# A change to a kernel

A Trainium2 kernel in raw Bass. Each change is traced through the code before it is run; then its result is given, and at the end why.

## The inputs

From the reference program:

~~~python
D_MODEL = 1024
BATCH = 1
SEQ = 2048
DEPTH = 1
DEC_BATCH = 8
DEC_SEQ = 8
PAST_LEN = 16384
PAGE_SIZE = 128
D_MIX = D_MODEL
HEAD_DIM = 64
W_CONV = D_MIX // 4
W_GMLP = D_MIX // 2
W_POOL = D_MIX - W_CONV - W_GMLP
N_GMLP_HEADS = W_GMLP // HEAD_DIM
POOL_WINDOWS = (2, 4, 8, 16)
N_POOL_GROUPS = len(POOL_WINDOWS)
POOL_GROUP_DIM = W_POOL // N_POOL_GROUPS
CONV_WIDTH = 3
CONV_BUF = CONV_WIDTH - 1
POOL_BUF = max(POOL_WINDOWS) - 1
CHUNK = 128
D_FF = 4 * D_MODEL
D_IN_PROJ = 3 * W_CONV + 2 * W_GMLP + W_POOL
DEEPNORM_ALPHA = (2.0 * DEPTH) ** 0.25
DEEPNORM_BETA = (8.0 * DEPTH) ** -0.25
LN_EPS = 1e-5
kernel_name = "hymba_conv_gmlp_pool_deepnorm_adaln_step"
_drawn_inputs = setup_inputs
def setup_inputs(seed: int = 0) -> dict:
    key = jax.random.key(seed)
    ks = jax.random.split(key, 24)
    def nrm(k, shape, scale=1.0):
        return jax.random.normal(k, shape, jnp.float32) * scale
    return {
        "x_prompt": nrm(ks[0], (BATCH, SEQ, D_MODEL)),
        "x_sample": nrm(ks[1], (DEC_BATCH, DEC_SEQ, D_MODEL)),
        "c_prompt": nrm(ks[2], (BATCH, D_MODEL)),
        "c_sample": nrm(ks[3], (DEC_BATCH, D_MODEL)),
        "state_conv": nrm(ks[4], (DEPTH, DEC_BATCH, CONV_BUF, W_CONV)),
        "state_pool": nrm(ks[5], (DEPTH, DEC_BATCH, POOL_BUF, W_POOL)),
        "w_ada": nrm(ks[6], (DEPTH, D_MODEL, 6 * D_MODEL), 0.5 * D_MODEL ** -0.5),
        "b_ada": nrm(ks[7], (DEPTH, 6 * D_MODEL), 0.01),
        "w_in": nrm(ks[8], (DEPTH, D_MODEL, D_IN_PROJ), D_MODEL ** -0.5),
        "conv_w": nrm(ks[9], (DEPTH, CONV_WIDTH, W_CONV), CONV_WIDTH ** -0.5),
        "sgu_g": 1.0 + nrm(ks[10], (DEPTH, W_GMLP), 0.1),
        "sgu_b": nrm(ks[11], (DEPTH, W_GMLP), 0.01),
        "w_s": nrm(ks[12], (DEPTH, N_GMLP_HEADS, CHUNK, CHUNK), CHUNK ** -0.5),
        "b_s": 1.0 + nrm(ks[13], (DEPTH, N_GMLP_HEADS, CHUNK), 0.1),
        "pool_w": nrm(ks[14], (DEPTH, N_POOL_GROUPS, POOL_GROUP_DIM, POOL_GROUP_DIM), POOL_GROUP_DIM ** -0.5),
        "pool_scale": 1.0 + nrm(ks[15], (DEPTH, W_POOL), 0.1),
        "w_out": nrm(ks[16], (DEPTH, D_MIX, D_MODEL), DEEPNORM_BETA * D_MIX ** -0.5),
        "ln1_g": 1.0 + nrm(ks[17], (DEPTH, D_MODEL), 0.1),
        "ln1_b": nrm(ks[18], (DEPTH, D_MODEL), 0.01),
        "w_up": nrm(ks[19], (DEPTH, D_MODEL, D_FF), D_MODEL ** -0.5),
        "w_down": nrm(ks[20], (DEPTH, D_FF, D_MODEL), DEEPNORM_BETA * D_FF ** -0.5),
        "ln2_g": 1.0 + nrm(ks[21], (DEPTH, D_MODEL), 0.1),
        "ln2_b": nrm(ks[22], (DEPTH, D_MODEL), 0.01),
    }
def setup_inputs(seed=0):
    import zlib
    import numpy as np
    out = dict(_drawn_inputs(seed))
    spreads = {}
    factors = {'b_ada': 3.207,
     'sgu_b': 5.525,
     'b_s': 4.395,
     'pool_scale': 8.0,
     'ln1_b': 5.796,
     'ln2_b': 5.699}
    for name, (base, spread) in spreads.items():
        noise = np.random.default_rng([zlib.crc32(name.encode()), seed]).standard_normal(out[name].shape)
        drawn = base * np.exp(spread * noise) if base else spread * noise
        out[name] = __import__('jax').numpy.asarray(drawn.astype(out[name].dtype))
    for name, factor in factors.items():
        out[name] = (out[name] * factor).astype(out[name].dtype)
    return out
~~~

## The kernel

This version passes the check below. Parts that the changes do not touch are left out, as marked.

~~~python
from contextlib import ExitStack
import concourse.bass as bass
from concourse import mybir
F32 = mybir.dt.float32
F32R = mybir.dt.float32r
I32 = mybir.dt.int32
ACT = mybir.ActivationFunctionType
ALU = mybir.AluOpType
P = 128
D = 1024
KD = D // P
SEQ = 2048
GT = 512
SUPERS = SEQ // GT
NB, DT = 8, 8
ST = NB * DT
W_CONV, W_GMLP, W_POOL = 256, 512, 256
FF = 4 * D
HEADS = 8
HALF = D // 2
COL_B, COL_C, COL_X = 0, W_CONV, 2 * W_CONV
COL_U = 3 * W_CONV
COL_V = COL_U + W_GMLP
# ... lines 24 to 29 left out
SH1, SC1, G1, SH2, SC2, G2 = range(6)
SLOTS = 4
RAW = 3
MIX_SLABS = 24
SLAB_FM, SLAB_O = 4, 16
MLP0 = SUPERS * MIX_SLABS
BLOCKS = 8
ALL_BLOCKS = SUPERS * BLOCKS
LAST = ALL_BLOCKS - 1
LAST_GROUP = LAST // BLOCKS * BLOCKS
# ... lines 40 to 43 left out
FACTOR_B = [B11, T2, T3, B21, B22, T1, T4]
Q = GT // 2
A21 = S1
def mlp_order():
    out = [("U", 0, i) for i in range(4)]
    for b in range(1, ALL_BLOCKS):
        K, U = [("K", b - 1, j) for j in range(PRODUCTS)], [("U", b, i) for i in range(4)]
# ... lines 51 to 83 left out
N_FM = 12
# ... lines 85 to 90 left out
V_BANK = [4, 5, 6, 7, 3]
N_ADA = 24
ADA_COLS = 6 * D // N_ADA
ADA_FIRST = 2 * D // ADA_COLS
# ... lines 95 to 123 left out
def fm_bank(f, nt, first):
    return 2 * (f % 2) if nt == 5 or first else f % 4
# ... lines 126 to 137 left out
def up_reads(f):
    first = 4 * LAST_GROUP
    return f if f <= first else first + 2 * (f - first)
FINAL_STEPS = [(t, h, f) for fs in (range(3), range(3, 4)) for t in (3, 4) for h in range(2) for f in fs]
# ... lines 142 to 148 stand in the diff
    F = [("F", n) for n in range(N_FM)]
    S01, S23 = ("S", [0, 1], 0 if nt == 4 else 1), ("S", [2, 3], 2 if nt == 4 else 3)
    if nt == 5:
        S4 = ("S", [4], 0)
        a = [S4, F[0]] if vector else [F[0], S4]
        a += [F[1], S01, F[2], S23, F[3], F[4]]
    elif vector or first:
        a = [F[0], F[1], S01, F[2], S23, F[3], F[4]]
    else:
# ... lines 158 to 174 stand in the diff
                         y_prompt, y_sample, o_conv_p, o_pool_p, o_conv_s, o_pool_s, o_v_s,
                         mod_rows, x_norm, w_mix):
    ctx = ExitStack()
    with ctx:
# ... lines 179 to 181 left out
        def sem(name):
            return ctx.enter_context(nc.semaphore(name))
# ... lines 184 to 198 left out
        wsT = at("mixer", "wsT", [P, HEADS, P])
        wsS = at("mixer", "wsS", [P, HEADS, ST])
        pwT = at("mixer", "pwT", [P, 2, 2, P], F32R)
        gate_tab = at("mixer", "gate_tab", [P, 4, P])
        g1row = at("mixer", "g1row", [P, D])
        xs = at("mixer", "xs", [P, 2, D])
# ... lines 205 to 207 left out
        more_sums = at("mlp", "more_sums", [P, 2, D])
        rows = at("mlp", "rows", [P, 3, D])
        G2_ROW, LN_G, LN_B = range(3)
        W = sb("w_hilo", [P, SLOTS, 2, D], F32R)
        raw = sb("w_raw", [P, RAW, D])
        hA = sb("hA", [P, 2, KD, GT + ST], F32R)
        mix0 = (nc.sbuf_base + 31) // 32 * 32
        sb("mix_place", [P, 2 * KD * (GT + ST)])
        mix = nc.alloc_sbuf_tensor_at("mix", [P, 2, KD, GT + ST], F32R, offset=mix0)
        hid_a = nc.alloc_sbuf_tensor_at("hid_a", [P, 2, 2, PRODUCTS, Q], F32R, offset=mix0)
# ... lines 218 to 224 stand in the diff
        ident = sb("ident", [P, P])
        modT = sb("modT", [P, 6 * KD, 1 + NB])
        scale2 = sb("scale2", [P, KD, 1 + NB])
        bias2 = sb("bias2", [P, KD, 1 + NB])
        gs = sb("gs", [P, D])
        htmp = sb("htmp", [P, 2, GT + ST])
# ... lines 231 to 244 left out
        ps = ctx.enter_context(nc.psum_tensor("ps", [P, 8, 512], F32))
# ... lines 246 to 283 left out
        ada_T = sem("ada_T")
        ada_rows_in = [sem(f"ada_rows_in{i}") for i in range(2)]
        ada_out = [sem(f"ada_out{i}") for i in range(2)]
        s_biasT = sem("s_biasT")
        s_sel = sem("s_sel")
# ... lines 289 to 294 stand in the diff
        xs_split = sem("xs_split")
        xs_tr = sem("xs_tr")
        s_silu = sem("s_silu")
        s_prepe = sem("s_prepe")
        s_prep = sem("s_prep")
        s_pool0 = sem("s_pool0")
        s_pret = sem("s_pret")
        bias_in = sem("bias_in")
        bias_done = sem("bias_done")
        bias_kept = sem("bias_kept")
        s_chain = sem("s_chain")
# ... lines 306 to 316 left out
        x_tmp = sem("x_tmp")
        x_split = sem("x_split")
# ... lines 319 to 408 left out
        def _(sp):
            def ada_weights(u):
                if u >= 6:
                    sp.wait_ge(ada_mm, 4 * (u - 5 if u < ADA_FIRST else u - 1))
                sp.dma_start(ada_buffer(u), w_ada_v[:, :, ada_col(u):ada_col(u) + ADA_COLS]
                             ).then_inc(ada_in[u % 8], 16)
# ... lines 415 to 422 left out
            def ada_rows_out(u):
                if is_gate(u):
                    sp.wait_ge(ada_T, u + 1)
                    sp.dma_start(mod_rows[:, ada_col(u):ada_col(u) + ADA_COLS], ada_rows(u)
                                 ).then_inc(ada_out[u // 2 % 2], 16)
            def ada_piece(u):
                ada_weights(u)
# ... lines 430 to 434 left out
            sp.dma_start(c_rows[1:1 + NB, :], c_sample).then_inc(s_c, 16)
            tables = [b_ada[0].rearrange("(q p) -> q p", p=P), ln1_g[0].rearrange("(q p) -> q p", p=P),
# ... lines 437 to 462 stand in the diff
                    sp.wait_ge(lo_done, g - RAW + 1)
                if g < MLP0:
                    n = g % MIX_SLABS
                    if n < SLAB_FM:
                        src, k = w_in_v[:, 2 * n:2 * n + 2, COL_V:COL_V + W_GMLP], 2
                    elif n < SLAB_O:
                        col = FM_COLS[n - SLAB_FM]
                        src, k = w_in_v[:, :, col:col + P], KD
                    else:
                        h, pair = (n - SLAB_O) // 4, O_PAIRS[(n - SLAB_O) % 4]
                        src, k = w_out_v[:, pair[0]:pair[0] + 2, HALF * h:HALF * h + HALF], 2
                    dst = raw[:, slot, :].rearrange("p (k n) -> p k n", k=k)
                else:
                    kind, b, i = MLP_ORDER[g - MLP0]
                    k, B = b % BLOCKS, FACTOR_B[i] if kind == "K" else None
                    dst = raw[:, slot, :]
                    if kind == "U":
                        dst = dst.rearrange("p (k n) -> p k n", k=KD)
                        src = w_up_v[:, :, P * (4 * k + i):P * (4 * k + i) + P]
                    elif kind == "P":
                        src = w_down_v[:, 4 * k + i, :]
                    elif B >= T1:
                        src = w_mix[B - T1, k]
                    else:
                        dst = dst.rearrange("p (q n) -> p q n", q=2)
                        col = HALF if B == B22 else 0
                        src = w_pair_v[:, k, :, 0 if B == B11 else 1, col:col + HALF]
                sp.dma_start(dst, src).then_inc(raw_loaded[slot], 16)
                if g < MLP0:
                    weight_mix(g)
# ... lines 493 to 495 left out
            def weight_mix(g):
# ... lines 497 to 504 left out
                for c, (after, buf) in enumerate(MIX_JOBS):
                    turn = [x for _, x in MIX_JOBS[0:c]].count(buf)
                    b, q, cols = mix_view(c)
                    if g == after:
# ... lines 509 to 512 left out
                        else:
                            sp.wait_ge(ada_tr, N_ADA)
# ... lines 515 to 518 left out
            def stage(e, t):
                if t >= 2 or e > 1:
                    sp.wait_ge(xt_tr, 4 * (e - 1) + t - 1)
                if e < SUPERS:
                    src = x_prompt[0, e * GT + P * t:e * GT + P * t + P, :]
                else:
                    src = n_rows(0, t)
                sp.dma_start(xs[:, t % 2, :], src).then_inc(stage_in[t % 2], 16)
# ... lines 527 to 530 left out
            def load_gs(which):
                for b in range(NB):
                    sp.dma_start(gs[DT * b:DT * b + DT, :],
                                 bcast(mod_rows[1 + b, which * D:which * D + D], DT)).then_inc(gs_loaded, 16)
# ... lines 535 to 541 left out
            def store_y(s, t):
                if s < SUPERS - 1:
                    sp.wait_ge(y_ready, 4 * s + t + 1)
                elif t >= 2:
# ... lines 546 to 550 left out
                else:
                    dst = y_sample.rearrange("b t d -> (b t) d")
                sp.dma_start(dst, xt[0:rows_of(t), t, :]).then_inc(y_stored[t], 16)
# ... lines 554 to 575 stand in the diff
            slab(6)
            sp.wait_ge(x_split, 8)
# ... lines 578 to 585 stand in the diff
                if f and len(u) > 1:
                    ada_piece(u[1])
                if f == 6:
                    stage(1, 0)
                    stage(1, 1)
            for u in range(N_ADA - 3, N_ADA):
                ada_rows_out(u)
            sp.wait_ge(ada_mm, 4 * N_ADA)
            load_residual(0)
            stage(1, 2)
            slab(21)
            for i in range(2):
                sp.wait_ge(ada_out[i], 16 * (N_ADA - ADA_FIRST) // 4)
            sp.dma_start(g1row[:, :], bcast(mod_rows[0, G1 * D:G1 * D + D], P)).then_inc(g1_loaded, 16)
            stage(1, 3)
            slab(22)
            slab(23)
# ... lines 603 to 608 stand in the diff
                        sp.wait_ge(n_stored, 64 * s)
                        load_residual(s)
                    if n == 7 and s == SUPERS - 1:
                        sp.wait_ge(xt_tr, 4 * s)
                        for i in range(2):
                            sp.wait_ge(mix_stored[i], 16 * [x for _, x in MIX_JOBS].count(i))
# ... lines 615 to 698 left out
        def _(pool):
            count = [0]
            def step(ins):
                count[0] += 1
                ins.then_inc(s_pool0, 1)
                pool.wait_ge(s_pool0, count[0])
            step(pool.memset(siluT[:, :, :], 0.0))
            step(pool.memset(gs[:, 2 * ADA_COLS:], 0.0))
            step(pool.memset(ident[:, :], 0.0))
            pool.affine_select(out=ident[:, :], in_=ident[:, :], compare_op=ALU.not_equal, fill=1.0,
# ... lines 709 to 715 stand in the diff
                q, c = 64 * (g % 2), g // 2
                step(pool.memset(invw[q:q + 64, c:c + 1], 1.0 / w))
                step(pool.memset(invtab[q:q + 64, c, :], 1.0 / w))
                for t in range(w - 1):
                    step(pool.memset(invtab[q:q + 64, c, t:t + 1], 1.0 / (t + 1)))
            def lo_part(g):
                pool.wait_ge(hi_done, g + 1)
                for half in range(2):
                    cols = slice(HALF * half, HALF * half + HALF)
                    ins = pool.tensor_tensor(W[:, g % SLOTS, 1, cols], raw[:, g % RAW, cols],
                                             W[:, g % SLOTS, 0, cols], ALU.subtract)
# ... lines 727 to 742 stand in the diff
                    cols = slice(HALF * half, HALF * half + HALF)
                    a = acc[:, t, cols]
                    ins = pool.tensor_tensor(a, a, rows[:, G2_ROW, cols], ALU.mult)
                ins.then_inc(acc_gated, 1)
            def weight_mix(c, buf):
                pool.wait_ge(mix_in[buf], 32 * ([x for _, x in MIX_JOBS[0:c]].count(buf) + 1))
                b11, b12, b21, b22 = (mix_buf[buf][:, Q * k:Q * k + Q] for k in range(4))
                step(pool.tensor_tensor(b11, b12, b11, ALU.subtract))
                step(pool.tensor_tensor(b12, b22, b12, ALU.subtract))
                step(pool.tensor_tensor(b22, b22, b11, ALU.subtract))
                pool.tensor_tensor(b21, b21, b22, ALU.subtract).then_inc(mix_made, 1)
            def end_rows(t, n):
# ... lines 755 to 758 left out
                for half in range(2):
                    cols = slice(HALF * half, HALF * half + HALF)
                    pool.tensor_tensor(x[:, cols], x[:, cols], rows[0:rows_of(t), LN_G, cols], ALU.mult
                                       ).then_inc(y_scaled, 1)
                pool.wait_ge(y_scaled, 2 * n)
                for half in range(2):
                    cols = slice(HALF * half, HALF * half + HALF)
                    ins = pool.tensor_tensor(x[:, cols], x[:, cols], rows[0:rows_of(t), LN_B, cols], ALU.add)
# ... lines 767 to 769 left out
            for s in range(SUPERS - 1):
                b = BLOCKS * s + BLOCKS
                gate_after[SLAB["U", b + 1, 0]] = [(s, 3), (s, 2)]
# ... lines 773 to 778 stand in the diff
                for s, t in gate_after.get(g, []):
                    if (s, t) == (0, 3):
# ... lines 781 to 785 left out
        def _(act):
# ... lines 787 to 789 left out
            def hi_part(g, free=True):
                if g >= N_SLABS:
                    return
                act.wait_ge(raw_loaded[g % RAW], (g // RAW + 1) * 16)
                if free:
                    act.wait_ge(slab_used, g - SLOTS + 1)
                act.activation(W[:, g % SLOTS, 0, :], raw[:, g % RAW, :], ACT.Copy).then_inc(hi_done, 1)
# ... lines 797 to 799 left out
            def ada_turned(u):
                act.wait_ge(ada_tr, u + 1)
                bank = 1 + 2 * (u % 2)
                if is_gate(u):
                    act.activation(ada_rows(u), ps[0:1 + NB, bank, 0:ADA_COLS], ACT.Copy).then_inc(ada_T, 1)
# ... lines 805 to 808 left out
                for q in range(2):
                    ins = act.activation(modT[:, k + q, :], ps[:, bank, (1 + NB) * q:(1 + NB) * (q + 1)],
                                         ACT.Identity, bias=biasT[:, k + q:k + q + 1])
                ins.then_inc(ada_T, 1)
            def x0_affine(k):
                act.wait_ge(x0_tr, k + 1)
                act.wait_ge(ada_T, 2 * (k // 2) + 2)
                if k >= 2:
                    act.wait_ge(x_split, k - 1)
                act.activation(htmp[:, k % 2, 0:GT], ps[:, 2 * (k % 2), :], ACT.Identity,
                               bias=modT[:, SH1 * KD + k, 0:1], scale=modT[:, SC1 * KD + k, 0:1]
                               ).then_inc(x_tmp, 1)
            def x_affine(e, t):
                act.wait_ge(xt_tr, 4 * (e - 1) + t + 1)
                if e == SUPERS and t == 0:
                    act.wait_ge(s_mod2, 1)
                for half in range(2):
                    for q in range(4):
                        k = 4 * half + q
                        tile = ps[:, set_banks(e, t)[half], P * q:P * q + P]
                        if e < SUPERS:
                            shift, scale = modT[:, SH1 * KD + k, 0:1], modT[:, SC1 * KD + k, 0:1]
                        else:
                            shift, scale = bias2[:, k, 0:1], scale2[:, k, 0:1]
                        ins = act.activation(tile, tile, ACT.Identity, bias=shift, scale=scale)
                    ins.then_inc(x_tmp, 1)
            def v_normal(s, t, count):
                act.wait_ge(v_stats, count)
                act.activation(v_place(t, tiles_of(s)), ps[0:rows_of(t), V_BANK[t], :], ACT.Identity,
                               bias=ln_now[2][0:rows_of(t), t:t + 1],
                               scale=ln_now[1][0:rows_of(t), t:t + 1]).then_inc(v_norm, 1)
            def o_normal(s, t):
                act.wait_ge(o_stats, s + 1)
                act.activation(xt[:, t, :], xt[:, t, :], ACT.Identity, bias=ln_end[2][:, t:t + 1],
                               scale=ln_end[1][:, t:t + 1]).then_inc(xn_act, 1)
# ... lines 844 to 869 left out
            def high_sample(f):
                act.activation(sample_hid(f, 0), htmp[:, f % 2, GT:], ACT.Copy).then_inc(sample_hi, 1)
# ... lines 872 to 887 left out
            def n_features(e, k):
# ... lines 889 to 894 left out
                act.activation(hA[:, 0, k, 0:GT], x, ACT.Copy).then_inc(n_high, 1)
            def end_normal(t, count):
                act.wait_ge(e_stats, count)
                r = rows_of(t)
                act.activation(xt[0:r, t, :], xt[0:r, t, :], ACT.Identity, bias=ln_end[2][0:r, t:t + 1],
                               scale=ln_end[1][0:r, t:t + 1]).then_inc(e_norm, 1)
            ada_sums(0)
            hi_part(0, free=False)
            ada_sums(1)
            for n in range(4):
                ada_turned(2 * n)
                ada_turned(2 * n + 1)
# ... lines 907 to 915 stand in the diff
                    if n == 3:
                        if s:
                            o_normal(s - 1, 0)
# ... lines 919 to 934 stand in the diff
                    if n in (16, 17, 18, 19) and nt == 5:
                        x_affine(s + 1, n - 16)
# ... lines 937 to 974 left out
        def _(pe):
# ... lines 976 to 979 left out
            def ada_product(u):
                pe.wait_ge(ada_in[u % 8], 16 * (u // 8 + 1))
                if u >= 2:
                    pe.wait_ge(ada_T, u - 1)
                if u in (ADA_FIRST, ADA_FIRST + 1):
                    pe.wait_ge(xs_split, 1)
                buf = ada_buffer(u)
                for k in range(KD):
                    q = 32 * (k % 4)
                    ins = pe.matmul(ps[q:q + 32, 1 + 2 * (u % 2), 0:ADA_COLS], siluT[:, k, :], buf[:, k, :],
                                    start=(k < 4), stop=(k >= 4))
                    if k >= 4:
                        ins.then_inc(ada_mm, 1)
            def ada_turn(u):
                pe.wait_ge(ada_row, u + 1)
                if u == 0:
                    pe.wait_ge(s_sel, 1)
                if is_gate(u):
                    pe.wait_ge(ada_rows_in[u // 2 % 2], 16 * (gate_turn(u) // 2 + 1))
                    o = ps[0:1 + NB, 1 + 2 * (u % 2), 0:ADA_COLS]
                    pe.matmul(o, sel[:, :], ada_part(u), start=True, stop=False)
                    ins = pe.matmul(o, ident[:, 0:1 + NB], ada_rows(u, P), start=False, stop=True)
                else:
                    for q in range(2):
                        ins = pe.matmul(ps[:, 1 + 2 * (u % 2), (1 + NB) * q:(1 + NB) * (q + 1)],
                                        ada_part(u)[:, P * q:P * q + P], sel[:, :], start=True, stop=True)
                ins.then_inc(ada_tr, 1)
# ... lines 1007 to 1026 left out
            def v_slab(s, n):
                nt = tiles_of(s)
                pe.wait_ge(lo_done, MIX_SLABS * s + n + 1)
                if s == 0:
                    pe.wait_ge(x_split, 2 * n + 2)
                order = v_order(nt) if n else range(nt)
                for pos, t in enumerate(order):
                    r = rows_of(t)
                    if n == 0 and s:
                        pe.wait_ge(x_split, 8 * s + 2 * min(t, 3) + 2)
                        pe.wait_ge(o_evac, 8 * (s - 1) + (t + 1 if t < 4 else 8))
                    for kk in range(2):
                        k = 2 * n + kk
                        ins = mm3(ps[0:r, V_BANK[t], :], hA[:, 0, k, tokens(t)], hA[:, 1, k, tokens(t)],
                                  W[:, n, 0, 512 * kk:512 * kk + 512], W[:, n, 1, 512 * kk:512 * kk + 512],
                                  k == 0, k == KD - 1)
                    if n == 3 and pos < nt - 1:
                        ins.then_inc(v_done, 1)
                ins.then_inc(slab_used, 1)
# ... lines 1046 to 1051 stand in the diff
                ins.then_inc(x0_tr, 1)
            pe.wait_ge(x0_loaded, 64)
            x0_transposes(0)
            x0_transposes(1)
            ada_product(1)
            ada_turn(0)
            ada_turn(1)
            for n in range(3):
                ada_product(2 * n + 2)
                ada_product(2 * n + 3)
                ada_turn(2 * n + 2)
                ada_turn(2 * n + 3)
# ... lines 1064 to 1067 left out
            pe.wait_ge(ada_T, ADA_FIRST)
            for k in range(KD):
                ins = pe.transpose(ps[:, 1 + 2 * (k // 4), P * (k % 4):P * (k % 4) + ST],
# ... lines 1071 to 1081 stand in the diff
            def sgu_product(out, v, w, r):
                for pair in range(4):
                    for odd in range(2):
# ... lines 1085 to 1087 left out
                        if pair == 3 and odd == 0:
                            first = ins
                return first, ins
            def x_transposes(e, t):
                src = xs[:, t % 2, :]
                pe.wait_ge(stage_in[t % 2], 16 * (2 * (e - 1) + t // 2 + 1))
                if e < SUPERS and t < 2:
                    pe.wait_ge(fm_evac, N_FM * (e - 1) + (12 if t or e == 1 else 10))
                    if e == 1 and t == 0:
                        pe.wait_ge(ada_T, N_ADA)
                elif e == SUPERS and t == 0:
                    pe.wait_ge(fm_evac, N_FM * SUPERS)
                elif t:
                    pe.wait_ge(x_split, 8 * e + 2 * (t - 2 if e < SUPERS else t - 1) + 2)
                for k in range(KD):
                    ins = pe.transpose(ps[:, set_banks(e, t)[k // 4], P * (k % 4):P * (k % 4) + P],
                                       src[:, P * k:P * k + P], ident[:, :])
                ins.then_inc(xt_tr, 1)
            def mixer(s):
                nt, first, g0 = tiles_of(s), s == 0, MIX_SLABS * s
# ... lines 1108 to 1110 left out
                for stage in mixer_stages(s, False):
                    if stage[0] == "F":
                        f = stage[1]
                        turns = fm_turns(nt, first)
                        if f >= turns:
                            pe.wait_ge(fm_evac, s * N_FM + f - turns + 1)
                        elif s:
# ... lines 1118 to 1146 stand in the diff
                            ins = mm3(ps[:, pm_bank(c, nt) + q, 0:b - a], pwT[:, 0, c, :], pwT[:, 1, c, :],
                                      spl[:, c, 0, a:b], spl[:, c, 1, a:b], True, True)
# ... lines 1149 to 1158 left out
                for h in range(2):
                    for q in range(4):
                        n = SLAB_O + 4 * h + q
                        pe.wait_ge(lo_done, g0 + n + 1)
# ... lines 1163 to 1166 left out
                        for t in range(nt):
                            if h == 0 and q == 0 and t >= 3:
                                pe.wait_ge(mix_ready, 8 * s + 3 + t)
                            if h == 1 and q == 0:
                                if nt == 4:
                                    pe.wait_ge(x_split, 8 * (s + 1) + (6 if t < 2 else 8))
# ... lines 1173 to 1188 left out
            def up(b, i):
# ... lines 1190 to 1192 left out
                if f == 0:
                    pe.wait_ge(x_split, KD * (SUPERS + 1))
                w = W[:, g % SLOTS, :, :].rearrange("p l (k n) -> p l k n", k=KD)
                for c, (lo, hi) in enumerate(chunks(nt)):
                    bank = f % 2 if nt == 4 else c
# ... lines 1198 to 1205 left out
                    for k in range(KD):
                        if begins and s and c == 0:
                            pe.wait_ge(x_split, KD * (SUPERS + s) + k + 1)
# ... lines 1209 to 1218 left out
            def down(b, j):
# ... lines 1220 to 1223 left out
                for i in range(2):
                    bank = product_bank(b, j, i)
# ... lines 1226 to 1229 left out
                    if i == 1 and b >= LAST_GROUP:
                        for p in range(2):
                            first = b == LAST_GROUP and j == 0 and p == 0
# ... lines 1233 to 1271 left out
            def n_transposes(s, k):
                pe.wait_ge(n_stage, 64 * (s + 1))
                if k >= 2:
                    pe.wait_ge(x_split, KD * (SUPERS + s + 1) + k - 1)
# ... lines 1276 to 1308 left out
        def _(dve):
            local = [0]
            def step(ins):
                ins.then_inc(s_chain, 1)
                local[0] += 1
            def sync():
                dve.wait_ge(s_chain, local[0])
            def do(ins):
                step(ins)
                sync()
            def signal(ins, sem_, value):
                ins.then_inc(sem_, 1)
                dve.wait_ge(sem_, value)
            def tables_turned():
# ... lines 1323 to 1325 left out
                dve.tensor_tensor(sel[:, :], sel[:, :], ident[:, 96:97 + NB], ALU.add).then_inc(s_sel, 1)
# ... lines 1327 to 1332 left out
            def second_modulation():
                dve.wait_ge(ada_T, N_ADA)
# ... lines 1335 to 1360 left out
            def scale_bias(a, b, ln, sem_, value):
                sync()
                rsqrt(a, b, ln)
                signal(dve.scalar_tensor_tensor(ln[2][:, a:b], ln[0][:, a:b, 0], -1.0, ln[1][:, a:b],
                                                ALU.mult, ALU.mult), sem_, value)
            def split(hi, lo, x):
                do(dve.tensor_copy(hi, x))
                return dve.tensor_tensor(lo, x, hi, ALU.subtract)
# ... lines 1369 to 1371 left out
            def x0_sample():
                dve.wait_ge(xs_tr, 1)
                x = acc[:, 0, 0:KD * ST].rearrange("p (k b t) -> p k b t", k=KD, b=NB)
                for half in range(2):
                    ks = slice(4 * half, 4 * half + 4)
                    src = ps[:, 1 + 2 * half, :].rearrange("p (k n) -> p k n", k=4)[:, :, 0:ST]
                    mul, add = (modT[:, q * KD + 4 * half:q * KD + 4 * half + 4, 1:].unsqueeze(3)
                                .to_broadcast([P, 4, NB, DT]) for q in (SC1, SH1))
                    modulate_sample(x[:, ks], src.rearrange("p k (b t) -> p k b t", b=NB), mul, add)
                x = acc[:, 0, 0:KD * ST].rearrange("p (k n) -> p k n", k=KD)
                signal(split(hA[:, 0, :, GT:GT + ST], hA[:, 1, :, GT:GT + ST], x), xs_split, 1)
            def h2_sample():
                dve.wait_ge(h2s_tr, 1)
                for half in range(2):
                    x = ps[:, 2, 256 * half:256 * half + 256].rearrange("p (k b t) -> p k b t", k=4, b=NB)
                    mul, add = (m[:, 4 * half:4 * half + 4, 1:].unsqueeze(3).to_broadcast([P, 4, NB, DT])
                                for m in (scale2, bias2))
                    modulate_sample(x, x, mul, add)
                x = ps[:, 2, :].rearrange("p (k n) -> p k n", k=KD)
                signal(split(hA[:, 0, :, GT:GT + ST], hA[:, 1, :, GT:GT + ST], x), h2s_split, 1)
            def n_feature(s, k):
                n = KD * (SUPERS + s + 1) + k + 1
                dve.wait_ge(n_high, KD * s + k + 1)
# ... lines 1395 to 1402 stand in the diff
                    dve.wait_ge(x_tmp, n)
                    ks = slice(4 * half, 4 * half + 4)
                    x = ps[:, set_banks(e, t)[half], :].rearrange("p (k n) -> p k n", k=4)
                    signal(split(hA[:, 0, ks, tokens(t)], hA[:, 1, ks, tokens(t)], x), x_split, n)
            def v_sample(s):
# ... lines 1408 to 1410 left out
                do(dve.tensor_tensor(o, v_rows1[0:ST, :], xs[0:ST, 1, 0:W_GMLP], ALU.mult))
                signal(dve.tensor_tensor(o, o, xs[0:ST, 1, W_GMLP:], ALU.add), v_rows, 1)
            def sgu_tile(s, t, count):
                dve.wait_ge(sgu_done, 8 * s + 2 * count)
                r = rows_of(t)
                for pair in range(4):
                    src, dst = ps[:, V_BANK[t], r * pair:r * pair + r], sg[:, pair, tokens(t)]
                    table = gate_tab[:, pair, 0:r]
                    if t == 4:
                        src = src.rearrange("p (b i) -> p b i", b=NB)
# ... lines 1421 to 1431 left out
            def copy_pieces(s, f, nt, bank, prompt, sample, other=None):
                ps_ = pieces(bank, nt)
                for n, (src, a) in enumerate(ps_):
# ... lines 1435 to 1438 left out
                    else:
                        src = src.rearrange("p (b i) -> p b i", b=NB)
# ... lines 1441 to 1450 left out
            def wait_fm(s, f):
                dve.wait_ge(slab_used, s * MIX_SLABS + SLAB_FM + f + 1)
            def conv_fm(s, nt, f, bank):
                part, c = FM_PARTS[f]
                wait_fm(s, f)
                if part == "c":
                    dve.tensor_copy(as_fm(htmp[:, 0, :], nt), fm_view(bank, nt)).then_inc(fm_evac, 1)
# ... lines 1458 to 1480 left out
                else:
                    dve.tensor_tensor(as_fm(bufB, nt), fm_view(bank, nt), as_fm(bufA, nt),
                                      ALU.mult).then_inc(fm_evac, 1)
                    dve.wait_ge(fm_evac, s * N_FM + f + 1)
                    mix_out(s, nt, c, bufB[:, 0:width(nt)])
            def pool_fm(s, nt, f, bank):
# ... lines 1487 to 1500 left out
                for z, cut, n, d, shape in seqs:
                    L = POOL_BUF + n
                    A, B = shape(bufA), shape(bufB)
# ... lines 1504 to 1532 left out
            def u_fm(s, nt, f, bank):
                c = FM_PARTS[f][1]
                wait_fm(s, f)
                dve.tensor_tensor(as_fm(bufB, nt), fm_view(bank, nt), as_fm(sg[:, c, :], nt),
                                  ALU.mult).then_inc(fm_evac, 1)
# ... lines 1538 to 1556 left out
            def mixer(s):
                nt, first = tiles_of(s), s == 0
# ... lines 1559 to 1568 left out
                    v_sample(s)
                scale_bias(0, 4, ln_now, v_stats, s + nt - 3)
                gated = 0
# ... lines 1572 to 1577 stand in the diff
                        bias_table()
                    elif stage[0] == "S":
                        for t in stage[1]:
# ... lines 1581 to 1584 left out
                    elif stage[0] == "E":
                        second_modulation()
                    else:
                        pool_out(s, nt, stage[1])
# ... lines 1589 to 1602 left out
                for t in range(2, nt):
                    x = xt[0:rows_of(t), t, :]
                    signal(normalise(x, x, t, ln_end), xn_dve, 2 * s + t - 1)
            tables_turned()
# ... lines 1607 to 1619 stand in the diff
                n = 6 * b + 3 * pair + count
                dve.wait_ge(hid_hi, n)
                h = hid(b, pair)
                signal(dve.tensor_tensor(flat_part(h, 1, a, k), x, flat_part(h, 0, a, k), ALU.subtract),
                       hid_ready, n)
            def low_sample(f):
                dve.wait_ge(sample_hi, f - 4 * LAST_GROUP + 1)
                do(dve.tensor_tensor(sample_hid(f, 1), htmp[:, f % 2, GT:], sample_hid(f, 0), ALU.subtract))
            def low_first(b, i, nt):
                if nt == 5:
                    low_sample(4 * b + i)
                low(b, i // 2, A11, A11 + 1, htmp[:, 0, Q:GT], 1)
                if b == LAST:
                    low(b, i // 2, A21, A21 + 1, htmp[:, 0, 0:Q], 2)
# ... lines 1634 to 1691 left out
            def down(b, j):
                for i in range(2):
# ... lines 1694 to 1697 left out
                    a, src = sums_of[j](i), ps[:, product_bank(b, j, i), :]
                    dve.wait_ge(d_evac, sums_done(b - 1, j, i))
                    dve.tensor_tensor(a, a, src, ALU.add).then_inc(d_evac, 1)
# ... lines 1701 to 1799 left out
def kernel(**inputs):
# ... lines 1801 to 1805 left out
    for name in _INS:
        a = np.ascontiguousarray(inputs[name])
        arrays[f"in_{name}"] = a
        args.append(nc.dram_tensor(f"in_{name}", a.shape, mybir.dt.from_np(a.dtype), kind="ExternalInput").ap())
    for i, shape in enumerate(_OUTS):
        args.append(nc.dram_tensor(f"out_{i}", shape, F32, kind="ExternalOutput").ap())
    args.append(nc.dram_tensor("mod_rows", (1 + NB, 6 * D), F32).ap())
    args.append(nc.dram_tensor("x_norm", (SEQ + ST, D), F32).ap())
    args.append(nc.dram_tensor("w_mix", (4, BLOCKS, P, D), F32).ap())
# ... lines 1815 to 1817 left out
~~~

## The check

Each version is built for the chip and then run in the instruction-level simulator with its race detector on. The run must end, and the outputs must be finite and agree with the reference within bounds. A version can fail by a data race, a semaphore race, a deadlock, NaN or inf, wrong values, a read of memory that it has not written, or a refusal by the build. The simulator fills memory that was never written with NaN and refuses most reads of bytes that still belong to an earlier tile.

## Change 1, to the kernel above

~~~diff
--- before.py
+++ after.py
@@ -142,7 +142,7 @@
 FINAL_STEPS += [(t, h, f) for t in (2, 1, 0) for h in range(2) for f in range(4)]
 FINAL_ORDER = [3, 4, 2, 1, 0]
 FINAL_SUMS = 2 * PRODUCTS * LAST
-def ada_pieces_after(f):
+def ada_pieces_with(f):
     return [ADA_FIRST + 2 * f, ADA_FIRST + 2 * f + 1] if f < 4 else [ADA_FIRST + 4 + f]
 def mixer_stages(s, vector):
     nt, first = tiles_of(s), s == 0
@@ -158,17 +158,13 @@
         a = F[0:4] + [S01, F[4], S23]
     a += [F[5], F[6], F[7], ("M", 0), F[8], F[9], ("M", 1), F[10], F[11]]
     if first:
-        out, u = [], ADA_FIRST
+        out = []
         for x in a:
             out.append(x)
-            if x[0] == "F":
-                for _ in range(2 if x[1] < 4 else 1):
-                    out.append(("A", u))
-                    u += 1
-                if x[1] == 0:
-                    out.append(("B", 0))
-        a = out + [("E", u - 1)]
-    return [x for x in a if not (vector and x[0] == "A")]
+            if x == ("F", 0):
+                out.append(("B", 0))
+        a = out + [("E", N_ADA - 1)]
+    return a
 def decoder_layer_kernel(nc, x_prompt, x_sample, c_prompt, c_sample, state_conv, state_pool,
                          w_ada, b_ada, w_in, conv_w, sgu_g, sgu_b, w_s, b_s, pool_w, pool_scale,
                          w_out, ln1_g, ln1_b, w_up, w_down, ln2_g, ln2_b,
@@ -218,7 +214,8 @@
         hid_s = nc.alloc_sbuf_tensor_at("hid_s", [P, 2, 4, 2 * ST], F32R, offset=mix0 + 16 * PRODUCTS * Q)
         ada_early = nc.alloc_sbuf_tensor_at("ada_early", [P, 2, KD, ADA_COLS], F32, offset=mix0)
         w_s_rows = nc.alloc_sbuf_tensor_at("w_s_rows", [P, D], F32, offset=mix0 + 16 * D)
-        prep = nc.alloc_sbuf_tensor_at("prep", [P, 2, D], F32, offset=mix0 + 20 * D)
+        pool_raw = nc.alloc_sbuf_tensor_at("pool_raw", [P, 2, P], F32, offset=mix0 + 20 * D)
+        w_s_T = nc.alloc_sbuf_tensor_at("w_s_T", [P, D], F32, offset=mix0 + 24 * D)
         c_rows = nc.alloc_sbuf_tensor_at("c_rows", [P, D], F32, offset=mix0 + 28 * D)
         xt = sb("xt", [P, 5, D])
         acc = sb("acc", [P, 5, D])
@@ -289,6 +286,7 @@
         x0_tr = sem("x0_tr")
         s_mod2 = sem("s_mod2")
         s_corner = sem("s_corner")
+        corner_s = sem("corner_s")
         s_fence = sem("s_fence")
         s_cT = sem("s_cT")
         s_ident = sem("s_ident")
@@ -437,26 +435,26 @@
                       ln1_b[0].rearrange("(q p) -> q p", p=P), sgu_g[0].rearrange("(q p) -> q p", p=P),
                       pool_scale[0].rearrange("(q p) -> q p", p=P),
                       conv_w[0].rearrange("w (c p) -> (w c) p", p=P)]
+            ada_weights(0)
             for i, src in enumerate(tables):
                 sp.dma_start(gs[TAB[i]:TAB[i + 1], 0:P], src).then_inc(s_tab, 16)
-            ada_weights(0)
             sp.dma_start(w_s_rows[:, :].rearrange("p (h j) -> p h j", h=HEADS),
                          w_s[0].rearrange("h i j -> i h j")).then_inc(s_pre, 16)
             sp.dma_start(htmp[0:NB * CONV_BUF, 0, 0:W_CONV],
                          state_conv[0].rearrange("b r c -> (b r) c")).then_inc(s_pre, 16)
             sp.dma_start(htmp[0:NB * POOL_BUF, 1, 0:W_POOL],
                          state_pool[0].rearrange("b r c -> (b r) c")).then_inc(s_pre, 16)
-            def corners():
+            def pool_corners():
                 sp.wait_ge(s_prep, 1)
-                for g in range(4):
-                    q, c = 64 * (g % 2), g // 2
-                    sp.dma_start(prep[q:q + 64, 0, P * c + q:P * c + q + 64], pool_w[0, g]).then_inc(s_corner, 16)
-                sp.wait_ge(s_pret, 1)
+                for half in range(2):
+                    q = 64 * half
+                    sp.dma_start(pool_raw[q:q + 64, :, q:q + 64],
+                                 pool_w[0].rearrange("(c two) i j -> two i c j", two=2)[half]).then_inc(s_corner, 16)
+            def sample_corners():
+                sp.wait_ge(s_prep, 2)
                 for b in range(NB):
-                    sp.dma_start(prep[DT * b:DT * b + DT, 0, 2 * P:2 * P + HEADS * ST].rearrange(
-                                     "p (h i) -> p h i", h=HEADS)[:, :, DT * b:DT * b + DT],
-                                 prep[0:DT, 1, :].rearrange("p (h i) -> p h i", h=HEADS)[:, :, 0:DT]
-                                 ).then_inc(s_corner, 16)
+                    sp.dma_start(wsS[DT * b:DT * b + DT, :, DT * b:DT * b + DT], wsT[0:DT, :, 0:DT]
+                                 ).then_inc(corner_s, 16)
             def slab(g, free=True):
                 slot = g % RAW
                 if free:
@@ -554,22 +552,22 @@
             slab(0, free=False)
             for t in range(4):
                 x0_load(t)
-            for u in range(1, 4):
-                ada_weights(u)
+            ada_weights(1)
             slab(1, free=False)
+            ada_weights(2)
+            ada_weights(3)
+            slab(2, free=False)
             ada_weights(4)
             ada_weights(5)
-            corners()
-            slab(2, free=False)
+            slab(3)
             ada_weights(6)
             ada_weights(7)
-            slab(3)
             sp.dma_start(xt[0:ST, 4, :], x_sample.rearrange("b t d -> (b t) d")).then_inc(xs_in, 16)
+            slab(4)
             for half in range(2):
                 sp.dma_start(gate_tab[64 * half:64 * half + 64, :, :],
                              bcast(b_s[0].rearrange("(q two) i -> two q i", two=2)[half], 64)
                              ).then_inc(gate_in, 16)
-            slab(4)
             ada_piece(8)
             slab(5)
             ada_piece(9)
@@ -578,8 +576,9 @@
             sp.dma_start(g1row[:, 0:W_GMLP], bcast(sgu_b[0], P)).then_inc(bias_in, 16)
             slab(7)
             slab(8)
+            pool_corners()
             for f in range(N_FM):
-                u = ada_pieces_after(f)
+                u = ada_pieces_with(f)
                 if f:
                     ada_piece(u[0])
                 slab(9 + f)
@@ -603,6 +602,8 @@
             for s in range(1, SUPERS):
                 for n in range(MIX_SLABS):
                     slab(MIX_SLABS * s + n)
+                    if n == 5 and s == 1:
+                        sample_corners()
                     if n == 9:
                         store_n(s - 1)
                     if n == 13:
@@ -709,7 +710,8 @@
                                base=0, pattern=[[-1, P]], channel_multiplier=1).then_inc(s_ident, 1)
             for m in (ln_now, ln_end):
                 step(pool.memset(m[0][:, :, :], 1.0))
-            pool.memset(prep[:, :, :], 0.0).then_inc(s_prep, 1)
+            pool.memset(pool_raw[:, :, :], 0.0).then_inc(s_prep, 1)
+            step(pool.memset(wsS[:, :, :], 0.0))
             step(pool.memset(zcarry[:, :, :], 0.0))
             step(pool.memset(pcarry[:, :, :], 0.0))
             for g, w in enumerate(WINDOWS):
@@ -727,16 +729,15 @@
                 ins.then_inc(lo_done, 1)
             lo_part(0)
             lo_part(1)
-            pool.wait_ge(s_corner, 16 * (4 + NB))
-            v = prep[0:ST, 0, 2 * P:2 * P + HEADS * ST].rearrange("p (h i) -> p h i", h=HEADS)
-            step(pool.affine_select(out=wsS[0:ST, :, :], in_=v, compare_op=ALU.is_ge, fill=0.0,
-                                    base=0, pattern=[[0, HEADS], [1, ST]], channel_multiplier=-1))
-            v = prep[:, 0, 0:2 * P].rearrange("p (c n) -> p c n", c=2)
-            step(pool.tensor_copy(pwT[:, 0, :, :], v))
-            step(pool.tensor_tensor(pwT[:, 1, :, :], v, pwT[:, 0, :, :], ALU.subtract))
-            v = prep[:, 1, :].rearrange("p (h i) -> p h i", h=HEADS)
+            pool.wait_ge(s_pret, 1)
+            v = w_s_T[:, :].rearrange("p (h i) -> p h i", h=HEADS)
             pool.affine_select(out=wsT[:, :, :], in_=v, compare_op=ALU.is_ge, fill=0.0,
                                base=0, pattern=[[0, HEADS], [1, P]], channel_multiplier=-1).then_inc(s_prep, 1)
+            def pool_maps():
+                pool.wait_ge(s_corner, 32)
+                step(pool.tensor_copy(pwT[:, 0, :, :], pool_raw[:, :, :]))
+                pool.tensor_tensor(pwT[:, 1, :, :], pool_raw[:, :, :], pwT[:, 0, :, :], ALU.subtract
+                                   ).then_inc(s_prep, 1)
             def gate_acc(s, t):
                 pool.wait_ge(sums_ready, 2 * s + (1 if t >= 2 else 2))
                 for half in range(2):
@@ -773,6 +774,8 @@
                 gate_after[SLAB["U", b + 1, 2]] = [(s, 1), (s, 0)]
             for g in range(2, N_SLABS):
                 lo_part(g)
+                if g == 8:
+                    pool_maps()
                 for c, (after, buf) in enumerate(MIX_JOBS):
                     if g == after - 1:
                         weight_mix(c, buf)
@@ -907,9 +910,9 @@
                 x0_affine(2 * n)
                 x0_affine(2 * n + 1)
                 if n < 3:
+                    hi_part(n + 1, free=False)
                     ada_sums(2 * n + 2)
                     ada_sums(2 * n + 3)
-                    hi_part(n + 1, free=False)
             for s in range(SUPERS):
                 nt, g0 = tiles_of(s), MIX_SLABS * s
                 for n in range(MIX_SLABS):
@@ -919,16 +922,19 @@
                             o_normal(s - 1, 1)
                         if nt == 5:
                             v_normal(s, 4, s + 1)
-                    if n == 4:
+                    if n == 4 and s:
                         for t in range(4):
                             v_normal(s, t, s + nt - 3)
                     if s == 0 and SLAB_FM <= n < SLAB_O:
-                        for u in ada_pieces_after(n - SLAB_FM):
+                        for u in ada_pieces_with(n - SLAB_FM):
                             ada_sums(u)
                             if u > ADA_FIRST:
                                 ada_turned(u - 1)
                             if u == N_ADA - 1:
                                 ada_turned(u)
+                        if n == 4:
+                            for t in range(4):
+                                v_normal(s, t, s + nt - 3)
                     hi_part(g0 + n + SLOTS)
                     if n in (15, 16, 17, 18) and nt == 4:
                         x_affine(s + 1, n - 15)
@@ -1046,6 +1052,7 @@
             def x0_transposes(k):
                 if k >= 2:
                     pe.wait_ge(x_tmp, k - 1)
+                    pe.wait_ge(x_split, k - 1)
                 for t in range(4):
                     ins = pe.transpose(ps[:, 2 * (k % 2), P * t:P * t + P],
                                        x0_tile[t][:, P * k:P * k + P], ident[:, :])
@@ -1071,11 +1078,15 @@
                                    xt[0:ST, 4, P * k:P * k + P], ident[0:ST, 0:ST])
             ins.then_inc(xs_tr, 1)
             v_slab(0, 3)
-            def fm_product(g, x, bank, nt):
+            def fm_product(g, x, bank, nt, ada=()):
                 pe.wait_ge(lo_done, g + 1)
                 w = W[:, g % SLOTS, :, :].rearrange("p l (k n) -> p l k n", k=KD)
                 for c, (a, b) in enumerate(chunks(nt)):
                     for k in range(KD):
+                        if ada and k % 4 == 2 and k // 4 < len(ada):
+                            ada_product(ada[k // 4])
+                            if ada[k // 4] > ADA_FIRST:
+                                ada_turn(ada[k // 4] - 1)
                         ins = mm3(ps[:, bank + c, 0:b - a], w[:, 0, k, :], w[:, 1, k, :],
                                   x[:, 0, k, a:b], x[:, 1, k, a:b], k == 0, k == KD - 1)
                 ins.then_inc(slab_used, 1)
@@ -1118,29 +1129,31 @@
                             pe.wait_ge(o_evac, 8 * (s - 1) + (4 + f + 1 if nt == 4 else 8))
                         if f == 1 and nt == 5:
                             pe.wait_ge(sgu_evac, 4 * s + 1)
-                        fm_product(g0 + SLAB_FM + f, hA, fm_bank(f, nt, first), nt)
+                        if f == 2 and first:
+                            pe.wait_ge(bias_kept, 1)
+                        fm_product(g0 + SLAB_FM + f, hA, fm_bank(f, nt, first), nt,
+                                   ada_pieces_with(f) if first else ())
                     elif stage[0] == "B":
                         pe.wait_ge(s_prep, 2)
                         pe.wait_ge(bias_in, 16)
                         pe.wait_ge(fm_evac, 1)
                         for ins in sgu_product(ps[:, 0, :], g1row[:, 0:W_GMLP], wsT, P):
                             ins.then_inc(bias_done, 1)
-                        pe.wait_ge(bias_kept, 1)
                     elif stage[0] == "S":
                         for i, t in enumerate(stage[1]):
+                            if t == 4:
+                                pe.wait_ge(corner_s, 16 * NB)
                             pe.wait_ge(v_norm, 4 * s + stage[2] + i + 1)
                             for ins in sgu_product(ps[:, V_BANK[t], :], v_place(t, nt), wsT if t < 4 else wsS,
                                                    rows_of(t)):
                                 ins.then_inc(sgu_done, 1)
-                    elif stage[0] == "A":
-                        ada_product(stage[1])
-                        if stage[1] > ADA_FIRST:
-                            ada_turn(stage[1] - 1)
                     elif stage[0] == "E":
                         ada_turn(stage[1])
                     else:
                         c = stage[1]
                         pe.wait_ge(d_ready, 2 * s + c + 1)
+                        if first and c == 0:
+                            pe.wait_ge(s_prep, 3)
                         if c and nt == 5:
                             pe.wait_ge(mix_ready, 8 * s + MIX_ORDER.index(6) + 1)
                         for q, (a, b) in enumerate(chunks(nt)):
@@ -1395,8 +1408,13 @@
                 signal(dve.tensor_tensor(hA[:, 1, k, 0:GT], ps[:, 2 + k % 2, :], hA[:, 0, k, 0:GT], ALU.subtract),
                        x_split, n)
             def x0_feature(k):
+                dve.wait_ge(x0_tr, k + 1)
+                dve.wait_ge(ada_T, 2 * (k // 2) + 2)
+                hi = hA[:, 0, k, 0:GT]
+                do(dve.tensor_scalar(hi, ps[:, 2 * (k % 2), :], modT[:, SC1 * KD + k, 0:1],
+                                     modT[:, SH1 * KD + k, 0:1], ALU.mult, ALU.add))
                 dve.wait_ge(x_tmp, k + 1)
-                signal(split(hA[:, 0, k, 0:GT], hA[:, 1, k, 0:GT], htmp[:, k % 2, 0:GT]), x_split, k + 1)
+                signal(dve.tensor_tensor(hA[:, 1, k, 0:GT], htmp[:, k % 2, 0:GT], hi, ALU.subtract), x_split, k + 1)
             def x_tile(e, t):
                 for half in range(2):
                     n = 8 * e + 2 * t + half + 1
@@ -1572,6 +1590,8 @@
                 for stage in mixer_stages(s, True):
                     if stage[0] == "F":
                         f = stage[1]
+                        if first and f == 2:
+                            dve.wait_ge(s_prep, 3)
                         work = {"u": u_fm, "pool": pool_fm}.get(FM_PARTS[f][0], conv_fm)
                         work(s, nt, f, fm_bank(f, nt, first))
                     elif stage[0] == "B":
@@ -1607,13 +1627,11 @@
             dve.wait_ge(s_prepe, 1)
             do(dve.tensor_copy(zstate[:, :, :], ps[:, 5, 0:32].rearrange("p (c n) -> p c n", c=2)))
             do(dve.tensor_copy(pstate[:, :, :], ps[:, 5, 128:368].rearrange("p (c n) -> p c n", c=2)))
-            dve.wait_ge(s_prep, 1)
-            dve.tensor_copy(prep[:, 1, :].rearrange("p (b n) -> p b n", b=2), ps[:, 6:8, :]).then_inc(s_pret, 1)
+            dve.tensor_copy(w_s_T[:, :].rearrange("p (b n) -> p b n", b=2), ps[:, 6:8, :]).then_inc(s_pret, 1)
             for k in range(KD):
                 x0_feature(k)
             dve.wait_ge(ada_T, ADA_FIRST)
             x0_sample()
-            dve.wait_ge(s_prep, 2)
             for s in range(SUPERS):
                 mixer(s)
             def low(b, pair, a, k, x, count):
~~~

### Trace

1. The diff in order.
   - `ada_pieces_after` becomes `ada_pieces_with`. `mixer_stages` loses its "A" entries and keeps "B" and ("E", 23).
   - `prep` is split into `pool_raw` (mix0+20480, 1024 B) and `w_s_T` (mix0+24576, 4096 B). Semaphore `corner_s` is new.
   - SP: loads are reordered. `pool_corners` (2 DMAs) follows slab(8), and `sample_corners` (8 DMAs, wsT to wsS) falls at s=1, n=5.
   - Pool: `pool_raw` and `wsS` are zeroed, wsT waits `s_pret`, and `pool_maps` runs at g=8.
   - ACT: `hi_part` moves before two `ada_sums`, and `v_normal` for s=0 moves after the ada work of n=4.
   - PE: `x0_transposes` gains an `x_split` wait. Ada products move inside `fm_product`. The `bias_kept` wait moves to f=2, and waits on `corner_s` and `s_prep` 3 are added.
   - DVE: `x0_feature` computes `hi` from PSUM itself. An `s_prep` 3 wait is added at f=2, and two `s_prep` waits are dropped.

2. Placement. `ada_early` ends at 16384, `w_s_rows` fills 16384 to 20480, `pool_raw` ends at 21504, `w_s_T` fills 24576 to 28672, and `c_rows` ends at 32768. `mix` is 2*8*576*4 = 36864 B. The named blocks do not overlap, and nothing grows.

3. Does each new name get its bytes first? `w_s_T` is written whole by DVE from `ps[:, 6:8, :]`, 1024 columns, and then `s_pret` is raised. Pool reads after `pool.wait_ge(s_pret, 1)`. `pool_raw` is zeroed with `s_prep` 1, and the DMAs wait for that. Half 0 writes partitions 0-63, columns 0-63 of both c, from groups 0 and 2. Half 1 writes partitions 64-127, columns 64-127, from groups 1 and 3. The old code had the same map, q = 64*(g%2) and c = g//2. `pool_maps` waits for 32, which is both transfers.

4. Is wsS right? Its memset is inside `step`, so it is complete before wsT's select is issued. `s_prep` 2 therefore covers both. Each of 8 DMAs copies [8, 8, 8] to a diagonal block. wsT is already masked i >= j, so the block needs no second mask. `corner_s` totals 128 = 16*NB and is waited at that full value before tile 4. The `v_stats` arithmetic (s+1 for tile 4, s+nt-3 for the rest) and the e == SUPERS branches put five tiles in the last super, after s=1. It closes there.

5. Can dropping DVE's `s_prep` 2 wait let mix bytes be overwritten early? The v slabs need `lo_done` 4, and `lo_part(2)` sits behind wsT's select on Pool, so the read of `w_s_T` is over by then. `pool_raw` is protected by DVE's `s_prep` 3 wait before f=2. A conv output needs three parts, and u needs the S stage, whose printed destination is `sg`. The places of `v_place` and `FM_PARTS` are left out, so nothing is concluded from them.

6. Does `s_prep` 3 deadlock? It needs `lo_part(8)`, which needs `hi_part(8)`, issued by ACT at n=4 with `slab_used` 5, the end of F0. F0 needs products 8 and 9. Product 9 waits `ada_T` 8, already reached. ACT runs sums(8), sums(9), turned(8), and PE runs product 8, product 9, turn(8). SP has issued slab(8) and `pool_corners`, behind `lo_done` 6. None of these depends on DVE's F2.

7. Middle and last ada trips. In F1: product 10, turn 9, product 11, turn 10. Product 11 waits `ada_T` 10, which ACT gives between sums(10) and sums(11). SP's piece 11 waits `ada_mm` 40, that is product 9, in F0. Piece 13 waits 48, product 11, before F2 reaches k=6. F11 takes product 23 and turn 22; "E" takes turn 23. ACT does sums(23), turned(22), turned(23). The inserted matmuls use banks 1 and 3, while F uses 0 and 2, so the open groups of F keep their written-bits.

8. Startup on SP. slab(3) waits `lo_done` 1 and slab(4) waits 2. `hi_part(1)` needs `ada_T` 2, so pieces 0 and 1 and the x0 tiles, all issued. Piece 6 needs product 0. Piece 8 needs product 6, whose weights are already queued. slab(5) needs `lo_part(2)` and thus `s_pret`, whose sources were loaded early. No cycle appears.

9. The bias product writes bank 0 after `fm_evac` 1. F1 uses bank 2. F2 returns to bank 0 and now waits `bias_kept`. That closes.

10. Now `x0_feature`. DVE waits `x0_tr` k+1 and `ada_T` 2*(k//2)+2, then reads `ps[:, 2 * (k % 2), :]`. ACT's `x0_affine(k)` waits exactly `x0_tr` k+1 and `ada_T` 2*(k//2)+2 and reads the same `ps[:, 2 * (k % 2), :]`. Is there an order between the reads? DVE's `wait_ge(x_tmp, k + 1)` comes after its own PSUM read. ACT waits only `x_split` k-1, for htmp. For k=0 both are released by the same `x0_tr` 1 and `ada_T` 2, in bank 0, all 128 partitions, 512 columns. For k=3 both read bank 2 and only feature 1 is ordered; k=7 is alike. Nothing separates the pair.

11. Does that matter with both only reading? The Trainium skill's page "PSUM — Partial Sum Buffer" says that a ScalarE read and a VectorE read of one bank and quadrant at the same time raise a collision and return mostly wrong data, reads against reads included. Before the change DVE read `htmp`, so only ACT read the bank. The added PE `x_split` wait protects the bank from the next transpose but not the two readers from each other.

12. Values otherwise: `hi` is rounded on its write to float32r, and `lo` is the htmp value less `hi`. A one-rounding difference between the engines is absorbed into `lo`. DVE waits for `hi` through `do`.

13. Weighing. Semaphore cycles, corner counts and aliases close on the printed lines. What stands is the pair of step 10, released together at k=0 on the first features of the run. The remaining doubt is whether the detector reports two readers of a bank. The forecast is a PSUM bank conflict between ACT and DVE in bank 0, ahead of any value check.

Verdict before the run: it fails with a data race (chance of passing: 39 in 100).

### Result

The version failed with a data race.

~~~text
PsumBankConflict: PSUM bank conflict (core 0): Activation READ(ps) and the earlier DVE READ(ps) both use PSUM bank 0, partitions 0-31, and nothing orders them: the earlier instruction is DVE instruction #10 and engine Activation is only synchronized with DVE instructions through #6.
Prior Instruction I-18143 : DVE TensorScalarPtr wait:S[ada_T]>=2 out=[dt.float32r@hA_set:[[9216, 128], [1, 512]]] in=[dt.float32@ps_set:[[4096, 128], [1, 512]], dt.float32@modT_set+72:[[432, 128], [1, 1]], dt.float32@modT_set:[[432, 128], [1, 1]]] op0=AluOpType.mult reverse0=False op1=AluOpType.add reverse1=False apply_transpose=False is_tensor_scalar_addr=False is_scalar_tensor_tensor=False is_tensor_tensor_scan=False negate_second_output=False  update:S[s_chain]++1
Current Instruction I-3235 : ACT Activation wait:S[ada_T]>=2 out=[dt.float32@htmp_set:[[1152, 128], [1, 512]]] in=[dt.float32@ps_set:[[4096, 128], [1, 512]], dt.float32@modT_set:[[432, 128], [1, 1]], dt.float32@modT_set+72:[[432, 128], [1, 1]], 0] func=ActivationFunctionType.Identity  update:S[x_tmp]++1
~~~

## Trying a fix

Step 10 found it: the earlier DVE TensorScalarPtr of `x0_feature(0)` and ACT's `x0_affine(0)` read bank 0 on ada_T 2, and Activation knows DVE only through #6, not #10. ACT's read must precede DVE's; `x_tmp` k+1 already signals it, merely waited too late.

~~~diff
--- before.py
+++ after.py
@@ -1411,8 +1411,8 @@
                 dve.wait_ge(x0_tr, k + 1)
                 dve.wait_ge(ada_T, 2 * (k // 2) + 2)
+                dve.wait_ge(x_tmp, k + 1)
                 hi = hA[:, 0, k, 0:GT]
                 do(dve.tensor_scalar(hi, ps[:, 2 * (k % 2), :], modT[:, SC1 * KD + k, 0:1],
                                      modT[:, SH1 * KD + k, 0:1], ALU.mult, ALU.add))
-                dve.wait_ge(x_tmp, k + 1)
                 signal(dve.tensor_tensor(hA[:, 1, k, 0:GT], htmp[:, k % 2, 0:GT], hi, ALU.subtract), x_split, k + 1)
             def x_tile(e, t):
~~~

With the wait moved, DVE reads a bank only after `x0_affine(k)` has finished. The next transpose and ACT read there follow `x_split` k+1 for feature k+2. No cycle arises: ACT and PE need only feature k-2 from DVE. `hi` still comes from PSUM, and no count or space changes. The remaining risk is a fault the early stop hid, above all an overwrite of `pool_raw` through left-out placements, so passing is likelier than not. Chance of passing: 69 in 100.

The patched version passed the check.

The run confirms that waiting for `x_tmp` before DVE's PSUM read removes the conflict; the patched version was not run on a chip. The patch cures it and gives up the overlap of the two reads. "ACT's read must precede DVE's" is too strong: either order serves, though the reverse needs ACT to wait for DVE's read. "ACT and PE need only feature k-2" holds for the printed waits of `x0_affine(k)` and `x0_transposes(k)`. Lines 1064 to 1067, in PE's startup sequence, are left out, so that no cycle arises rests on the run and not on the printed lines alone.

## Why change 1 failed

The message and the PSUM page give the rule: two engines on one bank and 32-partition quadrant must be ordered, two reads included. Before the change DVE waited for `x_tmp` and read `htmp`, so ACT alone read the bank.

A chip could be harmed too, wherever the two reads overlap in time: the Trainium skill's PSUM page reports that ScalarE and VectorE reads colliding there raise `PSUM_COLLISION` and mostly return wrong data.

The trace in hindsight. Step 10 decided it, with step 11 supplying the rule that two reads also collide. Recounted: `corner_s` 8*16 = 128, `s_corner` 2*16 = 32, products 10 and 11 with turns 9 and 10 in F1, and the `mix` size 36864 B all hold. Step 5 left `v_place` and `FM_PARTS` open, and step 4 leaned on `tiles_of`, whose lines are left out. Step 13 therefore goes too far in saying that the aliases close on the printed lines. The first result settles step 13's doubt whether the checker reports two readers. The corners, the moved ada products and the dropped `s_prep` waits remain in the patched version, which passed, so the simulator accepts them.

To carry over. When a change gives a second engine an access to a PSUM bank and quadrant that another engine also uses, even a read beside a read or at other columns, check that something orders the two accesses; a shared wait on the producer releases both and orders neither.
